# A change to a kernel

A Trainium2 kernel in raw Bass. Each change is traced through the code before it is run; then its result is given, and at the end why.

## The inputs

From the reference program:

~~~python
D_MODEL = 1024
BATCH = 1
SEQ = 128
DEPTH = 1
DEC_BATCH = 1
DEC_SEQ = 512
PAST_LEN = 128
GRID_W = 64
N_HEADS = 6
HEAD_DIM = 64
V_DIM = 2 * HEAD_DIM
ATTN_QK_WIDTH = N_HEADS * 2 * HEAD_DIM
ATTN_V_WIDTH = N_HEADS * V_DIM
N_FOURIER_GROUPS = 4
FOURIER_GROUP_DIM = 64
FOURIER_WIDTH = N_FOURIER_GROUPS * FOURIER_GROUP_DIM
IN_WIDTH = 2 * ATTN_QK_WIDTH + ATTN_V_WIDTH + FOURIER_WIDTH + 2 * D_MODEL
N_EXPERTS = 16
CAPACITY_FACTOR = 2
D_FF = 2816
ROPE_THETA = 10000.0
Q_BLOCK = 128
EPS = 1e-6
SUBLN_EPS = 1e-5
N_MOD = 6
kernel_name = 'hybrid_diffusion_diffattn_fnet_ec'
_drawn_inputs = setup_inputs
def setup_inputs(seed: int = 0) -> dict:
    key = jax.random.key(seed)
    ks = jax.random.split(key, 32)
    f32 = jnp.float32
    nrm = lambda k, shape, s: jax.random.normal(k, shape, f32) * s
    return {
        'x_prompt': nrm(ks[0], (BATCH, SEQ, D_MODEL), 1.0),
        'x_sample': nrm(ks[1], (DEC_BATCH, DEC_SEQ, D_MODEL), 1.0),
        'c': nrm(ks[2], (DEC_BATCH, D_MODEL), 1.0),
        'cache_k': nrm(ks[3], (DEC_BATCH, DEPTH, N_HEADS, PAST_LEN, 2 * HEAD_DIM), 1.0),
        'cache_v': nrm(ks[4], (DEC_BATCH, DEPTH, N_HEADS, PAST_LEN, V_DIM), 1.0),
        'c_ctx': nrm(ks[5], (D_MODEL,), 1.0),
        'w_mod': nrm(ks[6], (DEPTH, D_MODEL, N_MOD * D_MODEL), 0.5 * D_MODEL ** -0.5),
        'b_mod': nrm(ks[7], (DEPTH, N_MOD * D_MODEL), 0.02),
        'g_pre_mix': 1.0 + nrm(ks[8], (DEPTH, D_MODEL), 0.02),
        'g_post_mix': 1.0 + nrm(ks[9], (DEPTH, D_MODEL), 0.02),
        'g_pre_ffn': 1.0 + nrm(ks[10], (DEPTH, D_MODEL), 0.02),
        'g_post_ffn': 1.0 + nrm(ks[11], (DEPTH, D_MODEL), 0.02),
        'w_in': nrm(ks[12], (DEPTH, D_MODEL, IN_WIDTH), D_MODEL ** -0.5),
        'lam_q1': nrm(ks[13], (DEPTH, HEAD_DIM), 0.1),
        'lam_k1': nrm(ks[14], (DEPTH, HEAD_DIM), 0.1),
        'lam_q2': nrm(ks[15], (DEPTH, HEAD_DIM), 0.1),
        'lam_k2': nrm(ks[16], (DEPTH, HEAD_DIM), 0.1),
        'g_subln': 1.0 + nrm(ks[17], (DEPTH, V_DIM), 0.02),
        'w_proj_attn': nrm(ks[18], (DEPTH, ATTN_V_WIDTH, D_MODEL), ATTN_V_WIDTH ** -0.5),
        'w_proj_fourier': nrm(ks[19], (DEPTH, FOURIER_WIDTH, D_MODEL), FOURIER_WIDTH ** -0.5),
        'w_out': nrm(ks[20], (DEPTH, D_MODEL, D_MODEL), D_MODEL ** -0.5),
        'w_router': nrm(ks[21], (DEPTH, D_MODEL, N_EXPERTS), D_MODEL ** -0.5),
        'w_gate': nrm(ks[22], (DEPTH, N_EXPERTS, D_MODEL, D_FF), D_MODEL ** -0.5),
        'w_up': nrm(ks[23], (DEPTH, N_EXPERTS, D_MODEL, D_FF), D_MODEL ** -0.5),
        'w_down': nrm(ks[24], (DEPTH, N_EXPERTS, D_FF, D_MODEL), D_FF ** -0.5),
    }
def setup_inputs(seed=0):
    import zlib
    import numpy as np
    out = dict(_drawn_inputs(seed))
    spreads = {}
    factors = {'g_post_ffn': 8.0, 'lam_k1': 2.902, 'lam_k2': 2.874, 'g_subln': 3.295}
    for name, (base, spread) in spreads.items():
        noise = np.random.default_rng([zlib.crc32(name.encode()), seed]).standard_normal(out[name].shape)
        drawn = base * np.exp(spread * noise) if base else spread * noise
        out[name] = __import__('jax').numpy.asarray(drawn.astype(out[name].dtype))
    for name, factor in factors.items():
        out[name] = (out[name] * factor).astype(out[name].dtype)
    return out
~~~

## The kernel

This version passes the check below. Parts that the changes do not touch are left out, as marked.

~~~python
from contextlib import ExitStack
import math
import numpy as np
import concourse.bass as bass
from concourse import mybir
F32 = mybir.dt.float32
F32R = mybir.dt.float32r
U32 = mybir.dt.uint32
I32 = mybir.dt.int32
ALU = mybir.AluOpType
ACT = mybir.ActivationFunctionType
AXX = mybir.AxisListType.X
P = 128
D = 1024
KD = D // P
LAT = 512
CTX = 128
TOK = LAT + CTX
NT = TOK // P
NL = LAT // P
H = 6
DH = 64
QKV = H * 2 * DH
HALF = QKV // 2
FW = 256
FD = 64
KEYS = P + LAT + CTX
E_ = 16
# ... lines 29 to 32 left out
CL = 2 * LAT // E_
# ... lines 34 to 39 stand in the diff
SUB_EPS = 1e-5
# ... lines 41 to 45 left out
def constants():
    tok = np.arange(LAT)
    half = DH // 4
# ... lines 49 to 52 left out
    rope = np.stack([cos.reshape(LAT, DH), sin.reshape(LAT, DH)], 1)
    def dft(n):
        a = 2 * np.pi * (np.outer(np.arange(n), np.arange(n)) % n) / n
        return np.cos(a), np.sin(a)
    def seq(n):
        c, s = dft(n)
# ... lines 59 to 71 stand in the diff
        def at(name, off, shape, dt=F32):
            return nc.alloc_sbuf_tensor_at(name, shape, dt, offset=SB0 + off)
        def sem(name):
            return ctx.enter_context(nc.semaphore(name))
        ps = ctx.enter_context(nc.psum_tensor("ps", [P, 8, 512], F32))
# ... lines 77 to 80 left out
        d_ring = [at(f"d_ring{i}", D0 + i * 4096, [P, D]) for i in range(DR)]
# ... lines 82 to 89 stand in the diff
        xn = at("xn", 52224, [P, NT, D])
# ... lines 91 to 96 stand in the diff
        dftc = at("dftc", 124928, [P, 2, CTX])
        chan = at("chan", 125952, [P, 256])
        w_pa = at("w_pa", 93184, [P, H, D])
        w_pf = at("w_pf", 117760, [P, 2, D])
        rope = at("rope", 126976, [P, NL, 2, DH])
        zr = [at(f"zr{i}", 129024 + i * 1536, [P, HALF]) for i in range(3)]
        zt = at("zt", 133632, [P, HALF])
# ... lines 104 to 110 left out
        row = [at(f"row{i}", B0 + 8192 + i * 4096, [P, D]) for i in range(2)]
        h2T = [at(f"h2T{i}", B0 + 16384 + i * 4096, [P, KD, P]) for i in range(2)]
        fin = at("fin", 0, [P, NT, D])
# ... lines 114 to 121 stand in the diff
        pr = [at(f"pr{i}", 126976 + i * 2560, [P, TOK]) for i in range(3)] + [at("pr3", M0, [P, TOK])]
        am = [at(f"am{i}", M0 + 2560 * (1 + i), [P, TOK]) for i in range(2)]
        aT = [at(f"aT{i}", M0 + 2560 * (3 + i), [P, TOK]) for i in range(2)]
        on = [at(f"on{i}", M0 + 12800 + 512 * i, [P, P]) for i in range(2)]
# ... lines 126 to 137 left out
        hid = at("hid", E0 + 11776, [CT, 256])
# ... lines 139 to 142 left out
        w_hi = at("w_hi", E0 + 22528, [P, WB, 2, 512], F32R)
        w_lo = at("w_lo", E0 + 22528 + WB * 4096, [P, WB, 2, 512], F32R)
        work = at("work", E0 + 22528, [E_, LAT])
# ... lines 146 to 160 stand in the diff
        mhalf = small("mhalf", [P, 1])
        gsub = small("gsub", [P, 1])
        ssx, rsx = small("ssx", [P, NT]), small("rsx", [P, NT])
        ssy, rsy = small("ssy", [P, NT]), small("rsy", [P, NT])
        ss2, rs2 = small("ss2", [P, NT]), small("rs2", [P, NT])
        lsum, lexp, nlam = small("lsum", [P, 2]), small("lexp", [P, 2]), small("nlam", [P, 1])
        lneg, lden, lrec = small("lneg", [P, NT]), small("lden", [P, NT]), small("lrec", [P, NT])
        aff = [small(f"aff{i}", [P, E_]) for i in range(2)]
        work_c = small("work_c", [E_, CTX])
        idxT = small("idxT", [CT, E_], I32)
        gT = small("gT", [CT, E_])
        idx_g, idx_s = small("idx_g", [CT, 1], I32), small("idx_s", [CT, 1], I32)
# ... lines 173 to 188 stand in the diff
        t_done, t_ev = sem("t_done"), sem("t_ev")
        nk_stored, nv_stored = sem("nk_stored"), sem("nv_stored")
        g_done, g_ev, fm_done, fm_ev = sem("g_done"), sem("g_ev"), sem("fm_done"), sem("fm_ev")
        s_done, negm_ready, p_ready, a_ready = sem("s_done"), sem("negm_ready"), sem("p_ready"), sem("a_ready")
        aT_done, aT_ev, pv_done, o_sq, on_ready, oT_done, oT_ev = (
            sem(n) for n in ("aT_done", "aT_ev", "pv_done", "o_sq", "on_ready", "oT_done", "oT_ev"))
        mg_done, sig_done, mg_ev = sem("mg_done"), sem("sig_done"), sem("mg_ev")
        gg_done, gg_ev = sem("gg_done"), sem("gg_ev")
        y_done, y_sq, y_used, x1_ready, x1_sq, x2_ready, x2_T = (
            sem(n) for n in ("y_done", "y_sq", "y_used", "x1_ready", "x1_sq", "x2_ready", "x2_T"))
        h2_a, h2_v, lg_done, lneg_ready, lexp_ready, aff_ready, affT_done, affT_used = (
            sem(n) for n in ("h2_a", "h2_v", "lg_done", "lneg_ready", "lexp_ready", "aff_ready", "affT_done", "affT_used"))
        x2_stored = [sem(f"x2_stored{i}") for i in range(2)]
        top_ready, topT_done, idx_ready = sem("top_ready"), sem("topT_done"), sem("idx_ready")
# ... lines 203 to 208 left out
        idxg_set, idxs_set, gathered, scattered = (
            sem(n) for n in ("idxg_set", "idxs_set", "gathered", "scattered"))
        pool_turn = sem("pool_turn")
        xeT_done, xeT_ev, sil_ready, hid_ready, hidT_done, yr_ready = (
            sem(n) for n in ("xeT_done", "xeT_ev", "sil_ready", "hid_ready", "hidT_done", "yr_ready"))
        ld_fin = [sem(f"ld_fin{t}") for t in range(NT)]
        gg2_done, gg2_ev, f_sq, f_ready, out_stored = (
            sem(n) for n in ("gg2_done", "gg2_ev", "f_sq", "f_ready", "out_stored"))
        o_rows = sem("o_rows")
        x_rs, o_rs, y_rs, x1_rs, f_rs = (sem(n) for n in ("x_rs", "o_rs", "y_rs", "x1_rs", "f_rs"))
# ... lines 219 to 240 stand in the diff
        items = [(h, t) for h in range(H) for t in range(NT)]
# ... lines 242 to 252 stand in the diff
                return gu
# ... lines 254 to 279 left out
        def unit_src(unit):
            kind, s, q = unit
            if kind == "d":
                return d_ring[(2 * s + q) % DR][:, :]
# ... lines 284 to 331 stand in the diff
                    c0 = 3 * QKV + FW + g * D + j * 256
                    sp.dma_start(gate_w[j][:, g, :, :],
                                 w_in[:, c0:c0 + 256].rearrange("(k p) n -> p k n", p=P)).then_inc(ld_gate[j], 16)
            sp.wait_ge(mg_done, 8)
            sp.dma_start(wo_sb[:, :, :], w_out.rearrange("(k p) n -> p k n", p=P)).then_inc(ld_wo, 16)
# ... lines 337 to 380 left out
            for t in range(NT):
                sp.wait_ge(f_ready, t + 1)
                dst = y_prompt[0] if t == NL else y_sample[0, t * P:(t + 1) * P]
# ... lines 384 to 388 left out
        def _(pool):
            steps = [0]
            def link(ins):
                steps[0] += 1
                ins.then_inc(p_chain, 1)
                pool.wait_ge(p_chain, steps[0])
            def rstd(out, ss, n, eps):
# ... lines 396 to 401 stand in the diff
                pool.wait_ge(x_sq, i + 1)
                rstd(rsx[:, t:t + 1], ssx[:, t:t + 1], D, EPS).then_inc(x_rs, 1)
            for t in range(NT):
                pool.dma_start(ysum_dram[t * P:(t + 1) * P, :], zero[:, :]).then_inc(scattered, 16)
# ... lines 406 to 461 left out
            pool.wait_ge(scattered, 16 * (NT + E_))
            for t in range(NT):
                pool.wait_ge(f_sq, t + 1)
                rstd(rsx[:, t:t + 1], ssx[:, t:t + 1], D, EPS).then_inc(f_rs, 1)
        @block.tensor
# ... lines 467 to 538 stand in the diff
                    if g >= 3:
                        pe.wait_ge(g_ev, g - 2)
                    mm(ps[:, 4 + g % 3, 0:256], fT[:, c, t * P:(t + 1) * P], chan[:, :], True, True).then_inc(g_done, 1)
                    g += 1
            pe.wait_ge(g_ev, 2 * NT)
            wait_unit(pe, len(UNITS) - 1)
# ... lines 545 to 572 left out
            def trans_a(i):
                h, t = items[i]
                n = 1 if t == NL else 5
                pe.wait_ge(a_ready, i + 1)
                if i >= 1:
# ... lines 578 to 584 stand in the diff
                pe.wait_ge(aT_ev, i + 1)
# ... lines 586 to 588 left out
                for j, s in enumerate(slots):
                    last = mm(ps[:, 6, 0:P], aT[i % 2][:, j * P:(j + 1) * P],
                              vr[:, s, h * P:(h + 1) * P], j == 0, j == len(slots) - 1)
                last.then_inc(pv_done, 1)
            def trans_o(i):
# ... lines 594 to 600 stand in the diff
                if 2 <= i < NITEM + 2:
# ... lines 602 to 608 left out
            for m in range(KD):
                if m % 2 == 0:
                    pe.wait_ge(ld_gate[m // 2], 32)
                cols = slice((m % 2) * P, (m % 2 + 1) * P)
# ... lines 613 to 625 left out
            pe.wait_ge(mg_ev, 2 * KD)
# ... lines 627 to 633 stand in the diff
            def out_proj(i):
                t = TILES[i]
                if i == 0:
                    pe.wait_ge(ld_wo, 16)
# ... lines 638 to 645 left out
            def x2_T_(i):
                pe.wait_ge(x2_ready, i + 1)
                if i >= 1:
                    pe.wait_ge(h2_a, i)
# ... lines 650 to 656 stand in the diff
                    pe.wait_ge(ld_wr, 16)
# ... lines 658 to 664 left out
            def aff_T(i):
                t = TILES[i]
                pe.wait_ge(aff_ready, i + 1)
# ... lines 668 to 674 stand in the diff
                if 1 <= i < NT + 1:
                    x2_T_(i - 1)
                if 2 <= i < NT + 2:
                    router(i - 2)
# ... lines 679 to 686 stand in the diff
                pe.wait_ge(w_hi_ready, unit_no(e, n) + 1)
# ... lines 688 to 703 left out
            def hid_T(e, s):
                pe.wait_ge(hid_ready, val(e, NS, s + 1))
# ... lines 706 to 712 stand in the diff
# ... lines 713 to 718 left out
            def tokens_T(e):
                pe.wait_ge(gathered, val(e, 16, 16))
                if not is_first(e):
# ... lines 722 to 728 stand in the diff
# ... lines 729 to 762 left out
# ... lines 763 to 822 stand in the diff
            for c in range(2):
                act.wait_ge(fm_done, c + 3)
                act.activation(fmT[:, c, LAT:TOK], ps[:, 2 + c, 0:CTX], ACT.Copy).then_inc(fm_ev, 1)
            def exps(i):
                w = CTX if items[i][1] == NL else P + LAT
                for c in range(2):
# ... lines 829 to 833 left out
                    act.activation(pr[n % 4][:, 0:w], ps[:, b:b + 2, :].rearrange("p b n -> p (b n)")[:, 0:w], ACT.Exp,
                                   bias=negm[:, n:n + 1], accum_out=psumr[:, n:n + 1]).then_inc(p_ready, 1)
# ... lines 836 to 991 left out
        def _(dve):
            steps = [0]
            def link(ins):
# ... lines 995 to 1046 stand in the diff
                                  cos, ALU.mult)
# ... lines 1048 to 1052 left out
                for x in range(2):
                    last = dve.tensor_tensor(t5[:, :, :, x, :], b5[:, :, :, 1 - x, :],
# ... lines 1055 to 1066 stand in the diff
                    dve.tensor_copy(Gs[:, t, c, :], ps[:, 4 + g % 3, 0:256]).then_inc(g_ev, 1)
# ... lines 1068 to 1237 left out
            for t in range(NT):
# ... lines 1239 to 1241 left out
                dve.tensor_tensor(fout[:, t, :], fout[:, t, :], x1[:, t, :], ALU.add).then_inc(f_ready, 1)
_INS = ["x_prompt", "x_sample", "c", "cache_k", "cache_v", "c_ctx", "w_mod", "b_mod", "g_pre_mix", "g_post_mix",
# ... lines 1244 to 1246 left out
def kernel(**inputs):
    import concourse.bacc as _bacc
# ... lines 1249 to 1257 stand in the diff
    outs = [nc.dram_tensor(f"out_{i}", s, F32, kind="ExternalOutput").ap() for i, s in enumerate(_OUTS)]
# ... lines 1259 to 1261 left out
~~~

## The check

Each version is built for the chip and then run in the instruction-level simulator with its race detector on. The run must end, and the outputs must be finite and agree with the reference within bounds. A version can fail by a data race, a semaphore race, a deadlock, NaN or inf, wrong values, a read of memory that it has not written, or a refusal by the build. The simulator fills memory that was never written with NaN and refuses most reads of bytes that still belong to an earlier tile.

## Change 1, to the kernel above

~~~diff
--- before.py
+++ after.py
@@ -34,6 +34,7 @@
 CC = 2 * CTX // E_
 CT = CL + CC
 NMOD = 6
+NMB = NMOD * D // 512
 GRID_W = 64
 LAM_INIT = 0.8 - 0.6 * math.exp(-0.3 * 0)
 EPS = 1e-6
@@ -59,13 +60,31 @@
         return np.stack([c, s], 1) / math.sqrt(n * FD)
     c, s = dft(FD)
     chan = np.concatenate([np.kron(np.eye(2), c), np.kron(np.eye(2), -s)], 1)
-    return {"rope": rope, "dftl": seq(LAT), "dftc": seq(CTX), "chan": chan, "eye": np.eye(P)}
+    rope = rope.reshape(NL, P, 2 * DH).transpose(1, 0, 2)
+    return {"rope": rope, "dftl": seq(LAT), "dftc": seq(CTX), "chan": chan}
+def small_columns(i):
+    def col(v):
+        return np.asarray(v, dtype=np.float32).reshape(-1, P).T
+    lam = np.concatenate([np.asarray(i[n])[0] for n in ("lam_q1", "lam_k1", "lam_q2", "lam_k2")])
+    parts = [np.eye(P, dtype=np.float32)]
+    parts += [col(i[n]) for n in ("b_mod", "g_pre_mix", "g_post_mix", "g_pre_ffn", "g_post_ffn", "c", "c_ctx", "g_subln")]
+    parts += [np.zeros((P, 3), np.float32), np.tile(lam, (P, 1))]
+    return np.concatenate(parts, 1)
+def router_blocks(w_router):
+    return np.asarray(w_router)[0].reshape(KD, P, E_).transpose(1, 0, 2).reshape(P, KD * E_)
+def cached_keys(cache_k):
+    return np.asarray(cache_k)[0, 0].transpose(2, 0, 1)
+def cached_values(cache_v):
+    return np.asarray(cache_v)[0, 0].transpose(1, 0, 2).reshape(P, QKV)
 def gate_up_blocks(w_gate, w_up):
     both = np.stack([np.asarray(w_gate)[0], np.asarray(w_up)[0]])
     both = both.reshape(2, E_, 2, KD // 2, P, NS, 256).transpose(1, 5, 2, 4, 3, 0, 6)
     return np.ascontiguousarray(both).reshape(E_, NCH, P, 2048)
+def modulation_blocks(w_mod):
+    blocks = np.asarray(w_mod)[0].reshape(KD, P, NMB, 512).transpose(2, 1, 0, 3)
+    return np.ascontiguousarray(blocks).reshape(NMB, P, KD * 512)
 def program(nc, a, o):
-    w_mod, w_in, w_out = a["w_mod"][0], a["w_in"][0], a["w_out"][0]
+    w_mod, w_in, w_out = a["w_mod_blocks"], a["w_in"][0], a["w_out"][0]
     w_gu, w_down = a["w_gu"], a["w_down"][0]
     y_prompt, y_sample, new_k, new_v = o
     with ExitStack() as ctx:
@@ -82,8 +101,7 @@
         RING = D0 + DR * 4096
         x1 = at("x1", RING, [P, NT, D])
         E0 = RING + NT * D * 4
-        zero = at("zero", 0, [P, D])
-        lamv = at("lamv", 4096, [P, 4, DH])
+        zero = at("zero", 98304, [P, D])
         qT = at("qT", 0, [P, H, TOK])
         kT = at("kT", 15360, [P, H, KEYS])
         vr = at("vr", 33792, [P, 6, QKV])
@@ -91,6 +109,8 @@
         oT = at("oT", 52224, [P, H, TOK])
         fmT = at("fmT", 67584, [P, 2, TOK])
         hT = at("hT", 72704, [P, KD, TOK])
+        mrow1 = [at(f"mrow1_{i}", 46080 + i * 2048, [P, 512]) for i in range(2)]
+        mrow2 = [at(f"mrow2_{i}", 52224 + i * 2048, [P, 512]) for i in range(2)]
         fT = at("fT", 93184, [P, 2, TOK])
         Gs = at("Gs", 98304, [P, NT, 2, 256])
         dftl = at("dftl", 108544, [P, NL, 2, LAT])
@@ -114,8 +134,7 @@
         fout = at("fout", 20480, [P, NT, D])
         ggrow2 = at("ggrow2", 40960, [P, 2, D])
         slab = [at(f"slab{i}", E0 + i * 16384, [P, KD, 512]) for i in range(3)]
-        prow = at("prow", E0 + 49152, [97, P])
-        ck_rows = at("ck_rows", E0 + 49152 + 512, [P, QKV])
+        slab_x = at("slab_x", 0, [P, KD, 512])
         wo_sb = at("wo_sb", E0, [P, KD, D])
         M0 = E0 + 32768
         mT = at("mT", M0, [P, KD, TOK])
@@ -146,15 +165,15 @@
         topv = at("topv", E0 + 24576, [E_, CT])
         topi = at("topi", E0 + 24896, [E_, CT], U32)
         topf = at("topf", E0 + 25216, [E_, CT])
-        S0 = [E0 + 53248]
+        S0 = [E0 + 50688]
         def small(name, shape, dt=F32):
             off = S0[0]
             S0[0] += (int(np.prod(shape[1:])) * 4 + 31) // 32 * 32
             return at(name, off, shape, dt)
-        ident = small("ident", [P, P])
+        par = small("par", [P, 484])
+        ident, pT, lamv = par[:, 0:P], par[:, P:P + 97], par[:, P + 100:P + 356]
+        sil_w = small("sil_w", [P, KD, 32])
         w_r = small("w_r", [P, KD, E_])
-        pT = small("pT", [P, 97])
-        sil_c = small("sil_c", [P, 2, KD])
         modT = small("modT", [P, NMOD * KD, 2])
         A1, A2 = small("A1", [P, 2, KD]), small("A2", [P, 2, KD])
         GG1, GG2 = small("GG1", [P, 2, KD]), small("GG2", [P, 2, KD])
@@ -173,16 +192,18 @@
         assert SB0 + S0[0] <= 229344, S0[0]
         G_PRE_MIX, G_POST_MIX, G_PRE_FFN, G_POST_FFN, C_COL = 48, 56, 64, 72, 80
         SH1, SC1, GT1, SH2, SC2, GT2 = (KD * i for i in range(NMOD))
-        ld_eye, ld_par, ld_lam, ld_tab, ld_cache, ld_dft, ld_wr, ld_wp, ld_wo = (
-            sem(n) for n in ("ld_eye", "ld_par", "ld_lam", "ld_tab", "ld_cache", "ld_dft", "ld_wr", "ld_wp", "ld_wo"))
+        ld_par, ld_tab, ld_cache, ld_dft, ld_wr, ld_wp, ld_wo = (
+            sem(n) for n in ("ld_par", "ld_tab", "ld_cache", "ld_dft", "ld_wr", "ld_wp", "ld_wo"))
         ld_x = [sem(f"ld_x{t}") for t in range(NT)]
         ld_slab = [sem(f"ld_slab{i}") for i in range(3)]
+        ld_slab_x = sem("ld_slab_x")
         ld_gate = [sem(f"ld_gate{i}") for i in range(4)]
-        par_T, par_ready, silu_ready = sem("par_T"), sem("par_ready"), sem("silu_ready")
+        silu_ready = sem("silu_ready")
         x_sq, xn_ready = sem("x_sq"), sem("xn_ready")
         lam_sum, lam_exp, lam_ready = sem("lam_sum"), sem("lam_exp"), sem("lam_ready")
         zero_set = sem("zero_set")
         xT_lat, xT_ctx = sem("xT_lat"), sem("xT_ctx")
+        sil_zero, mrow_done, mrow_ready, mod_summed = (sem(n) for n in ("sil_zero", "mrow_done", "mrow_ready", "mod_summed"))
         mod_done, mod1_ready, mod2_ready = sem("mod_done"), sem("mod1_ready"), sem("mod2_ready")
         h_even, h_odd = sem("h_even"), sem("h_odd")
         z_done, z_act, z_dve = sem("z_done"), sem("z_act"), sem("z_dve")
@@ -219,22 +240,39 @@
         p_chain = sem("p_chain")
         v_chain = sem("v_chain")
         x_mul, x_add = sem("x_mul"), sem("x_add")
-        MOD1 = [(w_mod, 512 * i, 512) for i in range(4)]
-        MOD2 = [(w_mod, 512 * i, 512) for i in range(4, 12)]
+        N_M1 = 4
         INP = [(w_in, 3 * QKV, FW), (w_in, QKV, HALF), (w_in, QKV + HALF, HALF), (w_in, 0, HALF), (w_in, HALF, HALF),
                (w_in, 2 * QKV, HALF), (w_in, 2 * QKV + HALF, HALF)]
-        SLABS = MOD1 + INP + MOD2
-        N_IN, N_MOD2 = len(MOD1), len(MOD1) + len(INP)
-        UNITS = [("f", N_IN, c, t) for c in range(2) for t in (0, NL)]
+        FLOW = [("mod", i) for i in range(N_M1)]
+        left = list(range(N_M1, NMB))
+        for n, many in enumerate((0, 1, 1, 2, 2, 2, 0)):
+            FLOW += [("in", n)] + [("mod", left.pop(0)) for _ in range(many)]
+        assert not left
+        def slab_no(kind, i):
+            n = FLOW.index((kind, i))
+            return n if n < N_M1 - 1 else n - 1
+        def slab_of(kind, i):
+            return slab_x if (kind, i) == ("mod", N_M1 - 1) else slab[slab_no(kind, i) % 3]
+        UNITS = [("f", 0, c, t) for t in (0, NL) for c in range(2)]
         for n, kind in enumerate("kkqqvv"):
-            UNITS += [(kind, N_IN + 1 + n, n % 2, t) for t in range(NT)]
+            UNITS += [(kind, 1 + n, n % 2, t) for t in range(NT)]
+        def bank(u):
+            return (6, 7, 4, 5)[u] if u < 4 else u % 4
         ev_of, counts = [], {"a": 0, "v": 0}
         for kind, _, _, t in UNITS:
             who = "v" if kind in "qk" and t < NL else "a"
             counts[who] += 1
             ev_of.append((who, counts[who]))
         QK = [u for u, x in enumerate(UNITS) if x[0] in "qk"]
-        NTR = len(QK) + 2
+        MOD_AT, MOD_T_AT = {}, {}
+        behind, slot = 0, 0
+        for kind, i in FLOW[N_M1:]:
+            if kind == "in":
+                behind, slot = max(u for u, x in enumerate(UNITS) if x[1] == i), 0
+            else:
+                MOD_AT[behind + slot] = [i]
+                MOD_T_AT[behind + slot + 1] = [i]
+                slot += 1
         def wait_unit(eng, u):
             who, n = ev_of[u]
             eng.wait_ge(z_act if who == "a" else z_dve, n)
@@ -242,11 +280,11 @@
         TILES = [NL] + list(range(NL))
         def cond(t):
             return 1 if t == NL else 0
-        def slab_multiplied(eng, n):
-            if N_IN <= n < N_MOD2:
-                eng.wait_ge(z_done, max(u for u, x in enumerate(UNITS) if x[1] == n) + 1)
+        def slab_multiplied(eng, kind, i):
+            if kind == "in":
+                eng.wait_ge(z_done, max(u for u, x in enumerate(UNITS) if x[1] == i) + 1)
             else:
-                eng.wait_ge(mod_done, n + 1 if n < N_IN else n + 1 - len(INP))
+                eng.wait_ge(mrow_done, i + 1)
         def step_units(s):
             gu = [("gu", s, q) for q in range(KD // 2)]
             if s == 0:
@@ -284,48 +322,52 @@
             return gu_ring[:, (2 * s + q // 2) % GUR, q % 2, :]
         def unit_dst(buf, slot):
             return buf[:, slot, :, :].rearrange("p a n -> p (a n)")
-        def loaded(eng, n):
-            eng.wait_ge(ld_slab[n % 3], 16 * (n // 3 + 1))
+        def loaded(eng, kind, i):
+            if (kind, i) == ("mod", N_M1 - 1):
+                eng.wait_ge(ld_slab_x, 16)
+            else:
+                n = slab_no(kind, i)
+                eng.wait_ge(ld_slab[n % 3], 16 * (n // 3 + 1))
         block = ctx.enter_context(nc.Block())
         @block.sync
         def _(sp):
-            sp.dma_start(ident[:, :], a["eye"]).then_inc(ld_eye, 16)
+            sp.dma_start(par[:, :], a["small"]).then_inc(ld_par, 16)
             for t in TILES:
                 src = a["x_prompt"][0] if t == NL else a["x_sample"][0, t * P:(t + 1) * P]
                 sp.dma_start(x1[:, t, :], src).then_inc(ld_x[t], 16)
-            par = [(a["b_mod"], 0, 48), (a["g_pre_mix"], 48, 8), (a["g_post_mix"], 56, 8), (a["g_pre_ffn"], 64, 8),
-                   (a["g_post_ffn"], 72, 8), (a["c"], 80, 8)]
-            for v, r, n in par:
-                sp.dma_start(prow[r:r + n, :], v.rearrange("o (k p) -> (o k) p", p=P)).then_inc(ld_par, 16)
-            sp.dma_start(prow[88:96, :], a["c_ctx"].rearrange("(k p) -> k p", p=P)).then_inc(ld_par, 16)
-            sp.dma_start(prow[96:97, :], a["g_subln"]).then_inc(ld_par, 16)
-            def load_slab(n):
-                w, c0, cols = SLABS[n]
+            def load_slab(kind, i):
+                if (kind, i) == ("mod", N_M1 - 1):
+                    sp.dma_start(slab_x[:, :, :].rearrange("p k n -> p (k n)"), w_mod[i]).then_inc(ld_slab_x, 16)
+                    return
+                n = slab_no(kind, i)
                 if n >= 3:
-                    slab_multiplied(sp, n - 3)
-                sp.dma_start(slab[n % 3][:, :, 0:cols],
-                             w[:, c0:c0 + cols].rearrange("(k p) n -> p k n", p=P)).then_inc(ld_slab[n % 3], 16)
-            for n in range(3):
-                load_slab(n)
-            for i, name in enumerate(("lam_q1", "lam_k1", "lam_q2", "lam_k2")):
-                sp.dma_start(lamv[:, i, :], a[name].to_broadcast([P, DH])).then_inc(ld_lam, 16)
-            sp.dma_start(rope[:, :, :, :], a["rope"].rearrange("(t p) c d -> p t c d", p=P)).then_inc(ld_tab, 16)
-            sp.dma_start(w_r[:, :, :], a["w_router"][0].rearrange("(k p) e -> p k e", p=P)).then_inc(ld_wr, 16)
-            sp.dma_start(ck_rows[:, :].rearrange("p (h d) -> p h d", h=H),
-                         a["cache_k"][0, 0].rearrange("h s d -> s h d")).then_inc(ld_cache, 16)
-            sp.dma_start(vr[:, 0, :].rearrange("p (h d) -> p h d", h=H),
-                         a["cache_v"][0, 0].rearrange("h s d -> s h d")).then_inc(ld_cache, 16)
+                    slab_multiplied(sp, *next(x for x in FLOW if x != ("mod", N_M1 - 1) and slab_no(*x) == n - 3))
+                if kind == "mod":
+                    sp.dma_start(slab[n % 3][:, :, :].rearrange("p k n -> p (k n)"), w_mod[i]).then_inc(ld_slab[n % 3], 16)
+                else:
+                    w, c0, cols = INP[i]
+                    sp.dma_start(slab[n % 3][:, :, 0:cols],
+                                 w[:, c0:c0 + cols].rearrange("(k p) n -> p k n", p=P)).then_inc(ld_slab[n % 3], 16)
+            for x in FLOW[:N_M1]:
+                load_slab(*x)
+            sp.dma_start(rope[:, :, :, :].rearrange("p t c d -> p t (c d)"), a["rope"]).then_inc(ld_tab, 16)
+            for x in FLOW[N_M1:N_M1 + 3]:
+                load_slab(*x)
+            slab_multiplied(sp, "mod", N_M1 - 1)
+            sp.dma_start(kT[:, :, 0:P], a["ck"]).then_inc(ld_cache, 16)
+            sp.dma_start(vr[:, 0, :], a["cv"]).then_inc(ld_cache, 16)
+            sp.dma_start(w_r[:, :, :].rearrange("p k e -> p (k e)"), a["w_r"]).then_inc(ld_wr, 16)
             sp.dma_start(dftl[:, :, :, :], a["dftl"].rearrange("(t p) c n -> p t c n", p=P)).then_inc(ld_dft, 16)
             sp.dma_start(dftc[:, :, :], a["dftc"]).then_inc(ld_dft, 16)
             sp.dma_start(chan[:, :], a["chan"]).then_inc(ld_dft, 16)
-            for n in range(3, len(SLABS)):
-                load_slab(n)
+            for x in FLOW[N_M1 + 3:]:
+                load_slab(*x)
             sp.wait_ge(fm_done, 4)
             sp.dma_start(w_pa[:, :, :], a["w_proj_attn"][0].rearrange("(h p) n -> p h n", p=P)).then_inc(ld_wp, 16)
             sp.dma_start(w_pf[:, :, :], a["w_proj_fourier"][0].rearrange("(h p) n -> p h n", p=P)).then_inc(ld_wp, 16)
             for j in range(4):
                 if j == 0:
-                    slab_multiplied(sp, len(SLABS) - 1)
+                    slab_multiplied(sp, *FLOW[-1])
                 if j == 1:
                     sp.wait_ge(pv_done, NITEM)
                 for g in range(2):
@@ -396,6 +438,7 @@
                 link(pool.tensor_scalar(out, ss, 1.0 / n, eps, ALU.mult, ALU.add))
                 return pool.tensor_tensor(out, out, mhalf[:, :], ALU.pow)
             pool.memset(mhalf[:, :], -0.5).then_inc(zero_set, 1)
+            pool.memset(sil_w[:, :, :], 0.0).then_inc(sil_zero, 1)
             pool.memset(zero[:, :], 0.0).then_inc(zero_set, 1)
             pool.wait_ge(zero_set, 2)
             for i, t in enumerate(TILES):
@@ -467,72 +510,104 @@
         def _(pe):
             def mm(out, lhsT, rhs, first, last, **kw):
                 return pe.matmul(out, lhsT, rhs, start=first, stop=last, **kw)
-            pe.wait_ge(ld_eye, 16)
-            pe.wait_ge(ld_par, 16 * 8)
-            pe.transpose(ps[:, 7, 384:384 + 97], prow[:, :], ident[0:97, 0:97]).then_inc(par_T, 1)
             def x_lat(k):
                 for t in range(NL):
-                    last = pe.transpose(ps[:, k % 4, t * P:(t + 1) * P], xn[:, t, k * P:(k + 1) * P], ident[:, :])
+                    last = pe.transpose(ps[:, k % 4, t * P:(t + 1) * P], xn[:, t, k * P:(k + 1) * P], ident)
                 last.then_inc(xT_lat, 1)
             pe.wait_ge(xn_ready, NT)
             for k in range(4):
                 x_lat(k)
+            def mod_rows(i):
+                loaded(pe, "mod", i)
+                if i >= 2:
+                    pe.wait_ge(mrow_ready, i - 1)
+                if i >= N_M1 + 2:
+                    pe.wait_ge(mod_summed, i - 1)
+                for k0 in range(0, KD, 4):
+                    for j in range(4):
+                        last = mm(ps[32 * j:32 * j + 32, 6 + i % 2, :], sil_w[:, k0 + j, :], slab_of("mod", i)[:, k0 + j, :],
+                                  k0 == 0, k0 > 0)
+                last.then_inc(mrow_done, 1)
+            def mod_T(i):
+                mrow = (mrow1 if i < N_M1 else mrow2)[i % 2]
+                pe.wait_ge(mrow_ready, i + 1)
+                if 2 <= i < N_M1:
+                    pe.wait_ge(mod_summed, i - 1)
+                for m in range(4):
+                    last = pe.transpose(ps[:, (4 if i < N_M1 else 6) + i % 2, m * P:(m + 1) * P],
+                                        mrow[:, m * P:(m + 1) * P], ident)
+                last.then_inc(mod_done, 1)
+            pe.wait_ge(silu_ready, 1)
+            for i in range(N_M1):
+                mod_rows(i)
+                if i >= 1:
+                    mod_T(i - 1)
+            mod_T(N_M1 - 1)
+            pe.wait_ge(mod_summed, N_M1)
             for k in range(KD):
                 last = pe.transpose(ps[:, 4 + k // 4, (k % 4) * P:(k % 4 + 1) * P], xn[:, NL, k * P:(k + 1) * P],
-                                    ident[:, :])
+                                    ident)
             last.then_inc(xT_ctx, 1)
-            def modulation(n, m0):
-                loaded(pe, n)
-                for m in range(4):
-                    for k in range(KD):
-                        c = 256 + 2 * (m0 + m)
-                        last = mm(ps[:, 7, c:c + 2], slab[n % 3][:, k, m * P:(m + 1) * P], sil_c[:, :, k],
-                                  k == 0, k == KD - 1)
-                last.then_inc(mod_done, 1)
-            pe.wait_ge(silu_ready, 1)
-            for n in range(4):
-                modulation(n, 4 * n)
+            def h_part(k):
+                pe.wait_ge(h_even if k % 2 == 0 else h_odd, k // 2 + 1)
+            def f_part(c, k, c0, c1):
+                return mm(ps[:, bank(c if c0 == 0 else 2 + c), 0:c1 - c0], slab_of("in", 0)[:, k, c * P:(c + 1) * P],
+                          hT[:, k, c0:c1], k == 0, k == KD - 1)
+            loaded(pe, "in", 0)
+            for k in range(4):
+                h_part(k)
+                f_part(0, k, 0, LAT)
             for k in range(4, KD):
-                pe.wait_ge(h_even if k % 2 == 0 else h_odd, (k - 4) // 2 + 2)
                 x_lat(k)
+            for k in range(4):
+                f_part(1, k, 0, LAT)
+            for k in range(4, KD):
+                h_part(k)
+                last = f_part(0, k, 0, LAT)
+            last.then_inc(z_done, 1)
+            for k in range(4, KD):
+                last = f_part(1, k, 0, LAT)
+            last.then_inc(z_done, 1)
             pe.wait_ge(h_even, KD // 2 + 1)
             pe.wait_ge(h_odd, KD // 2 + 1)
+            for c in range(2):
+                for k in range(KD):
+                    last = f_part(c, k, LAT, TOK)
+                last.then_inc(z_done, 1)
             def transposes(j):
                 b = ps[:, 4 + j % 2, 0:HALF]
                 if j >= 2:
                     pe.wait_ge(t_ev, j - 1)
-                if j < len(QK):
-                    wait_unit(pe, QK[j])
-                    src = zr[j % 3][:, :]
                 else:
-                    pe.wait_ge(ld_cache, 32)
-                    src = ck_rows[:, (j - len(QK)) * HALF:(j - len(QK) + 1) * HALF]
+                    wait_unit(pe, 2 + j)
+                wait_unit(pe, QK[j])
+                src = zr[j % 3][:, :]
                 for h in range(3):
-                    last = pe.transpose(b[:, h * P:(h + 1) * P], src[:, h * P:(h + 1) * P], ident[:, :])
+                    last = pe.transpose(b[:, h * P:(h + 1) * P], src[:, h * P:(h + 1) * P], ident)
                 last.then_inc(t_done, 1)
             for u, (kind, n, half, t) in enumerate(UNITS):
-                if u == 0 or UNITS[u - 1][1] != n:
-                    loaded(pe, n)
-                if u >= 4:
+                if u < 4:
+                    continue
+                if UNITS[u - 1][1] != n:
+                    loaded(pe, "in", n)
+                if u >= 8:
                     wait_unit(pe, u - 4)
                 for k in range(KD):
-                    if kind == "f":
-                        c0, c1 = (0, LAT) if t < NL else (LAT, TOK)
-                        last = mm(ps[:, u % 4, 0:c1 - c0], slab[n % 3][:, k, half * P:(half + 1) * P],
-                                  hT[:, k, c0:c1], k == 0, k == KD - 1)
-                    else:
-                        last = mm(ps[:, u % 4, 0:HALF], hT[:, k, t * P:(t + 1) * P], slab[n % 3][:, k, 0:HALF],
-                                  k == 0, k == KD - 1)
+                    last = mm(ps[:, bank(u), 0:HALF], hT[:, k, t * P:(t + 1) * P], slab_of("in", n)[:, k, 0:HALF],
+                              k == 0, k == KD - 1)
                 last.then_inc(z_done, 1)
                 if u - 1 in QK:
                     transposes(QK.index(u - 1))
-            for j in range(len(QK), NTR):
-                transposes(j)
-            for i in range(8):
-                modulation(N_MOD2 + i, 16 + 4 * i)
+                for i in MOD_T_AT.get(u, ()):
+                    mod_T(i)
+                for i in MOD_AT.get(u, ()):
+                    if i == N_M1:
+                        wait_unit(pe, 1)
+                    mod_rows(i)
+            pe.wait_ge(ld_cache, 32)
             pe.wait_ge(ld_dft, 48)
             wait_unit(pe, 3)
-            pe.wait_ge(t_ev, NTR)
+            pe.wait_ge(mod_summed, NMB)
             g = 0
             for t in range(NT):
                 for c in range(2):
@@ -578,7 +653,7 @@
                     pe.wait_ge(aT_ev, i)
                 for j in range(n):
                     dst = ps[:, 4, j * P:(j + 1) * P] if j < 4 else ps[:, 5, 0:P]
-                    last = pe.transpose(dst, am[i % 2][:, j * P:(j + 1) * P], ident[:, :])
+                    last = pe.transpose(dst, am[i % 2][:, j * P:(j + 1) * P], ident)
                 last.then_inc(aT_done, 1)
             def pv(i):
                 h, t = items[i]
@@ -594,7 +669,7 @@
                 pe.wait_ge(on_ready, i + 1)
                 if i >= 1:
                     pe.wait_ge(oT_ev, i)
-                pe.transpose(ps[:, 7, 0:P], on[i % 2][:, :], ident[:, :]).then_inc(oT_done, 1)
+                pe.transpose(ps[:, 7, 0:P], on[i % 2][:, :], ident).then_inc(oT_done, 1)
             for i in range(NITEM + 5):
                 if i < NITEM:
                     scores(i)
@@ -627,7 +702,7 @@
             for c in range(2):
                 for k in range(KD):
                     last = pe.transpose(ps[:, 2 * c + k // 4, (k % 4) * P:(k % 4 + 1) * P],
-                                        GG1[:, c, k:k + 1].to_broadcast([P, P]), ident[:, :])
+                                        GG1[:, c, k:k + 1].to_broadcast([P, P]), ident)
                     if k == 0 and c == 0:
                         last.then_inc(mixer_gone, 1)
             last.then_inc(gg_done, 1)
@@ -650,7 +725,7 @@
                     pe.wait_ge(h2_v, i)
                 for k in range(KD):
                     last = pe.transpose(ps[:, 4 + k // 4, (k % 4) * P:(k % 4 + 1) * P],
-                                        row[i % 2][:, k * P:(k + 1) * P], ident[:, :])
+                                        row[i % 2][:, k * P:(k + 1) * P], ident)
                 last.then_inc(x2_T, 1)
             def router(i):
                 if i == 0:
@@ -668,7 +743,7 @@
                 if i == 1:
                     pe.wait_ge(affT_used, 1)
                 dst = ps[0:E_, 7, 0:P] if t == NL else ps[0:E_, 7, t * P:(t + 1) * P]
-                pe.transpose(dst, aff[i % 2][:, :], ident[:, :]).then_inc(affT_done, 1)
+                pe.transpose(dst, aff[i % 2][:, :], ident).then_inc(affT_done, 1)
             for i in range(NT + 3):
                 if i < NT:
                     out_proj(i)
@@ -679,8 +754,8 @@
                 if i >= 3:
                     aff_T(i - 3)
             pe.wait_ge(top_ready, 1)
-            pe.transpose(ps[0:CT, 5, 0:E_], topf[:, :], ident[0:E_, 0:E_])
-            pe.transpose(ps[0:CT, 5, E_:2 * E_], topv[:, :], ident[0:E_, 0:E_]).then_inc(topT_done, 1)
+            pe.transpose(ps[0:CT, 5, 0:E_], topf[:, :], par[0:E_, 0:E_])
+            pe.transpose(ps[0:CT, 5, E_:2 * E_], topv[:, :], par[0:E_, 0:E_]).then_inc(topT_done, 1)
             pe.wait_ge(idx_ready, 1)
             def split_product(e, n, out, lhs, first, last_):
                 slot = unit_slot(e, n)
@@ -706,7 +781,7 @@
                 if s >= 1 or not is_first(e):
                     pe.wait_ge(hT_lo_ready, val(e, NS, s))
                 for f in range(2):
-                    last = pe.transpose(ps[:, 7, f * CT:(f + 1) * CT], hid[:, f * P:(f + 1) * P], ident[0:CT, 0:CT])
+                    last = pe.transpose(ps[:, 7, f * CT:(f + 1) * CT], hid[:, f * P:(f + 1) * P], par[0:CT, 0:CT])
                 last.then_inc(hidT_done, 1)
             def down(e, s, f, at_):
                 if f == 0:
@@ -722,7 +797,7 @@
                     pe.wait_ge(x_mul, val(e, 2, 0))
                 for k in range(KD):
                     last = pe.transpose(ps[:, 3 + k // 4, (k % 4) * CT:(k % 4 + 1) * CT], xe[:, k * P:(k + 1) * P],
-                                        ident[0:CT, 0:CT])
+                                        par[0:CT, 0:CT])
                 last.then_inc(xeT_done, 1)
             def before(e):
                 return (e[0], e[1] - 1)
@@ -763,60 +838,64 @@
             for c in range(2):
                 for k in range(KD):
                     last = pe.transpose(ps[:, 2 * c + k // 4, (k % 4) * P:(k % 4 + 1) * P],
-                                        GG2[:, c, k:k + 1].to_broadcast([P, P]), ident[:, :])
+                                        GG2[:, c, k:k + 1].to_broadcast([P, P]), ident)
             last.then_inc(gg2_done, 1)
         @block.scalar
         def _(act):
+            act.wait_ge(ld_par, 16)
+            act.wait_ge(sil_zero, 1)
+            act.activation(sil_w[:, :, 0:2].rearrange("p k c -> p c k"),
+                           pT[:, C_COL:C_COL + 16].rearrange("p (c k) -> p c k", c=2), ACT.Silu).then_inc(silu_ready, 1)
             for t in TILES:
                 act.wait_ge(ld_x[t], 16)
                 act.activation(xn[:, t, :], x1[:, t, :], ACT.Square, accum_out=ssx[:, t:t + 1]).then_inc(x_sq, 1)
-            act.wait_ge(par_ready, 1)
-            act.activation(sil_c[:, :, :], pT[:, C_COL:C_COL + 16].rearrange("p (c k) -> p c k", c=2),
-                           ACT.Silu).then_inc(silu_ready, 1)
-            act.wait_ge(lam_sum, 2)
-            act.activation(lexp[:, :], lsum[:, :], ACT.Exp).then_inc(lam_exp, 1)
+            def mod_copy(i):
+                act.wait_ge(mrow_done, i + 1)
+                if i >= 2:
+                    act.wait_ge(mod_done, i - 1)
+                mrow = (mrow1 if i < N_M1 else mrow2)[i % 2]
+                act.activation(mrow[:, :], ps[:, 6 + i % 2, :], ACT.Copy).then_inc(mrow_ready, 1)
+            for i in range(N_M1):
+                mod_copy(i)
             act.wait_ge(mod1_ready, 1)
+            for k in range(1, KD, 2):
+                act.wait_ge(xT_lat, k + 1)
+                act.activation(hT[:, k, 0:LAT], ps[:, k % 4, :], ACT.Identity, bias=modT[:, SH1 + k, 0:1],
+                               scale=A1[:, 0, k:k + 1]).then_inc(h_odd, 1)
             act.wait_ge(xT_ctx, 1)
             for k in range(4, KD):
                 last = act.activation(hT[:, k, LAT:TOK], ps[:, 4 + k // 4, (k % 4) * P:(k % 4 + 1) * P], ACT.Identity,
                                       bias=modT[:, SH1 + k, 1:2], scale=A1[:, 1, k:k + 1])
             last.then_inc(h_odd, 1)
-            for k in range(1, KD, 2):
-                act.wait_ge(xT_lat, k + 1)
-                act.activation(hT[:, k, 0:LAT], ps[:, k % 4, :], ACT.Identity, bias=modT[:, SH1 + k, 0:1],
-                               scale=A1[:, 0, k:k + 1]).then_inc(h_odd, 1)
+            act.wait_ge(lam_sum, 2)
+            act.activation(lexp[:, :], lsum[:, :], ACT.Exp).then_inc(lam_exp, 1)
             def t_copy(j):
                 act.wait_ge(t_done, j + 1)
                 b = ps[:, 4 + j % 2, 0:HALF].rearrange("p (h t) -> p h t", h=3)
-                if j >= len(QK):
-                    h0 = 3 * (j - len(QK))
-                    act.activation(kT[:, h0:h0 + 3, 0:P], b, ACT.Copy).then_inc(t_ev, 1)
-                    return
                 kind, _, half, t = UNITS[QK[j]]
                 h0 = 3 * half
                 if kind == "q":
                     act.activation(qT[:, h0:h0 + 3, t * P:(t + 1) * P], b, ACT.Copy, scale=DH ** -0.5).then_inc(t_ev, 1)
                 else:
                     act.activation(kT[:, h0:h0 + 3, P + t * P:2 * P + t * P], b, ACT.Copy).then_inc(t_ev, 1)
-            act.wait_ge(scattered, 16 * NT)
             for u, (kind, n, half, t) in enumerate(UNITS):
                 if kind == "f" or kind == "v" or t == NL:
                     act.wait_ge(z_done, u + 1)
                 if kind == "f":
                     c0, c1 = (0, LAT) if t < NL else (LAT, TOK)
-                    act.activation(fT[:, half, c0:c1], ps[:, u % 4, 0:c1 - c0], ACT.Copy).then_inc(z_act, 1)
+                    act.activation(fT[:, half, c0:c1], ps[:, bank(u), 0:c1 - c0], ACT.Copy).then_inc(z_act, 1)
                 elif kind == "v":
-                    act.activation(vr[:, t + 1, half * HALF:(half + 1) * HALF], ps[:, u % 4, 0:HALF],
+                    act.activation(vr[:, t + 1, half * HALF:(half + 1) * HALF], ps[:, bank(u), 0:HALF],
                                    ACT.Copy).then_inc(z_act, 1)
                 elif t == NL:
                     j = QK.index(u)
                     if j >= 3:
                         act.wait_ge(t_done, j - 2)
-                    act.activation(zr[j % 3][:, :], ps[:, u % 4, 0:HALF], ACT.Copy).then_inc(z_act, 1)
+                    act.activation(zr[j % 3][:, :], ps[:, bank(u), 0:HALF], ACT.Copy).then_inc(z_act, 1)
                 if u - 1 in QK:
                     t_copy(QK.index(u - 1))
-            for j in range(len(QK), NTR):
-                t_copy(j)
+                for i in MOD_AT.get(u, ()):
+                    mod_copy(i)
             for c in range(2):
                 act.wait_ge(fm_done, c + 1)
                 act.activation(fmT[:, c, 0:LAT], ps[:, c, :], ACT.Copy).then_inc(fm_ev, 1)
@@ -995,52 +1074,53 @@
                 steps[0] += 1
                 ins.then_inc(v_chain, 1)
                 dve.wait_ge(v_chain, steps[0])
-            dve.wait_ge(par_T, 1)
-            dve.tensor_copy(pT[:, :], ps[:, 7, 384:384 + 97]).then_inc(par_ready, 1)
             for t in TILES:
                 dve.wait_ge(x_rs, TILES.index(t) + 1)
                 dve.tensor_scalar(xn[:, t, :], x1[:, t, :], rsx[:, t:t + 1], None, ALU.mult).then_inc(xn_ready, 1)
-            dve.wait_ge(par_ready, 1)
+            dve.wait_ge(ld_par, 16)
             dve.tensor_scalar(gsub[:, :], pT[:, 96:97], 1.0 - LAM_INIT, None, ALU.mult)
-            dve.wait_ge(ld_lam, 64)
             for i in range(2):
-                dve.tensor_tensor_reduce(zt[:, DH * i:DH * (i + 1)], lamv[:, 2 * i, :], lamv[:, 2 * i + 1, :], 1.0, 0.0,
+                dve.tensor_tensor_reduce(zt[:, DH * i:DH * (i + 1)], lamv[:, 2 * i * DH:(2 * i + 1) * DH],
+                                         lamv[:, (2 * i + 1) * DH:(2 * i + 2) * DH], 1.0, 0.0,
                                          ALU.mult, ALU.add, lsum[:, i:i + 1]).then_inc(lam_sum, 1)
-            dve.wait_ge(lam_exp, 1)
-            dve.tensor_scalar(nlam[:, :], lexp[:, 1:2], lexp[:, 0:1], LAM_INIT, ALU.subtract, ALU.subtract)
             def gain(out, col, gcol, plus):
                 for c in range(2):
                     last = dve.scalar_tensor_tensor(out[:, c, :], modT[:, col:col + KD, c], plus,
                                                     pT[:, gcol:gcol + KD], ALU.add, ALU.mult)
                 return last
-            def mod_copy(m0, m1):
-                return dve.tensor_tensor(modT[:, m0:m1, :],
-                                         ps[:, 7, 256 + 2 * m0:256 + 2 * m1].rearrange("p (m c) -> p m c", c=2),
+            def mod_sum(i):
+                dve.wait_ge(mod_done, i + 1)
+                parts = ps[:, (4 if i < N_M1 else 6) + i % 2, :].rearrange("p (m j x) -> p m x j", m=4, j=4)
+                dve.tensor_reduce(modT[:, 4 * i:4 * i + 4, :], parts[:, :, 0:2, :], AXX, ALU.add).then_inc(mod_summed, 1)
+            def mod_bias(m0, m1):
+                return dve.tensor_tensor(modT[:, m0:m1, :], modT[:, m0:m1, :],
                                          pT[:, m0:m1].unsqueeze(2).to_broadcast([P, m1 - m0, 2]), ALU.add)
-            dve.wait_ge(mod_done, 4)
-            link(mod_copy(0, 2 * KD))
+            for i in range(N_M1):
+                mod_sum(i)
+            dve.wait_ge(mod_summed, N_M1)
+            link(mod_bias(0, 2 * KD))
             gain(A1, SC1, G_PRE_MIX, 1.0).then_inc(mod1_ready, 1)
             dve.wait_ge(mod1_ready, 1)
+            for k in range(0, KD, 2):
+                dve.wait_ge(xT_lat, k + 1)
+                dve.tensor_scalar(hT[:, k, 0:LAT], ps[:, k % 4, :], A1[:, 0, k:k + 1], modT[:, SH1 + k, 0:1],
+                                  ALU.mult, ALU.add).then_inc(h_even, 1)
             dve.wait_ge(xT_ctx, 1)
             for k in range(4):
                 last = dve.tensor_scalar(hT[:, k, LAT:TOK], ps[:, 4 + k // 4, (k % 4) * P:(k % 4 + 1) * P],
                                          A1[:, 1, k:k + 1], modT[:, SH1 + k, 1:2], ALU.mult, ALU.add)
             last.then_inc(h_even, 1)
-            for k in range(0, KD, 2):
-                dve.wait_ge(xT_lat, k + 1)
-                dve.tensor_scalar(hT[:, k, 0:LAT], ps[:, k % 4, :], A1[:, 0, k:k + 1], modT[:, SH1 + k, 0:1],
-                                  ALU.mult, ALU.add).then_inc(h_even, 1)
+            dve.wait_ge(lam_exp, 1)
+            dve.tensor_scalar(nlam[:, :], lexp[:, 1:2], lexp[:, 0:1], LAM_INIT, ALU.subtract, ALU.subtract)
             dve.wait_ge(ld_tab, 16)
-            for j, u in enumerate(QK):
+            def rotate(j, u):
                 kind, n, half, t = UNITS[u]
-                if t == NL:
-                    continue
                 dve.wait_ge(z_done, u + 1)
                 if j >= 3:
                     dve.wait_ge(t_done, j - 2)
                     if UNITS[QK[j - 3]][0] == "k" and UNITS[QK[j - 3]][3] == NL:
                         dve.wait_ge(nk_stored, 16 * ((j - 3) // NT + 1))
-                b = ps[:, u % 4, 0:HALF]
+                b = ps[:, bank(u), 0:HALF]
                 z = zr[j % 3]
                 cos = rope[:, t, 0, :].unsqueeze(1).to_broadcast([P, 6, DH])
                 dve.tensor_tensor(z[:, :].rearrange("p (g d) -> p g d", d=DH), b.rearrange("p (g d) -> p g d", d=DH),
@@ -1055,12 +1135,18 @@
                                              s4[:, :, x, :].unsqueeze(1).to_broadcast([P, 6, 2, DH // 4]), ALU.mult)
                 link(last)
                 dve.tensor_tensor(z[:, :], z[:, :], zt[:, :], ALU.add).then_inc(z_dve, 1)
-            dve.wait_ge(mod_done, 12)
-            link(mod_copy(2 * KD, NMOD * KD))
+            for u, (kind, n, half, t) in enumerate(UNITS):
+                if u in QK and t < NL:
+                    rotate(QK.index(u), u)
+                for i in MOD_T_AT.get(u, ()):
+                    mod_sum(i)
+            dve.wait_ge(mod_summed, NMB)
+            link(mod_bias(2 * KD, NMOD * KD))
             gain(A2, SC2, G_PRE_FFN, 1.0)
             gain(GG1, GT1, G_POST_MIX, 0.0)
             gain(GG2, GT2, G_POST_FFN, 0.0).then_inc(mod2_ready, 1)
             g = 0
+            dve.wait_ge(scattered, 16 * NT)
             for t in range(NT):
                 for c in range(2):
                     dve.wait_ge(g_done, g + 1)
@@ -1249,9 +1335,16 @@
     from concourse.bass_utils import run_bass_kernel_spmd as _run
     nc = _bacc.Bacc("TRN2", target_bir_lowering=False, num_devices=1)
     arrays, aps = {}, {}
-    given = {n: np.ascontiguousarray(inputs[n]) for n in _INS if n not in ("w_gate", "w_up")}
+    given = {n: np.ascontiguousarray(inputs[n]) for n in _INS if n in ("x_prompt", "x_sample", "w_in", "w_proj_attn",
+                                                                       "w_proj_fourier", "w_out", "w_down")}
+    given["small"] = small_columns(inputs)
+    given["w_r"] = router_blocks(inputs["w_router"])
+    given["ck"] = cached_keys(inputs["cache_k"])
+    given["cv"] = cached_values(inputs["cache_v"])
+    given["w_mod_blocks"] = modulation_blocks(inputs["w_mod"])
     given["w_gu"] = gate_up_blocks(inputs["w_gate"], inputs["w_up"])
     given.update({n: np.ascontiguousarray(v, dtype=np.float32) for n, v in constants().items()})
+    given = {n: np.ascontiguousarray(v, dtype=np.float32) for n, v in given.items()}
     for name, v in given.items():
         arrays[f"in_{name}"] = v
         aps[name] = nc.dram_tensor(f"in_{name}", v.shape, F32, kind="ExternalInput").ap()
~~~

### Trace

1. Hunks in order.
 - `NMB` = 12 modulation blocks. New host helpers pack `small` (484 columns), `w_r`, `ck`, `cv` and `w_mod_blocks`.
 - `zero` moves from 0 to 98304. `lamv`, `prow` and `ck_rows` go; `mrow1`, `mrow2` and `slab_x` are new.
 - `S0` moves from `E0 + 53248` to `E0 + 50688`. `par` replaces `ident`, `pT` and `lamv`; `sil_w` replaces `sil_c`.
 - Semaphores: `ld_eye`, `ld_lam`, `par_T`, `par_ready` go; `ld_slab_x`, `sil_zero`, `mrow_done`, `mrow_ready`, `mod_summed` come.
 - `FLOW`, `bank`, `MOD_AT`, `MOD_T_AT` order slabs and units. Sync, PE, ACT and DVE are rewritten for row-form modulation in banks 6/7, and early transposes in 4/5.
 - Every `ident[...]` that stays becomes `ident` or a slice of `par`. The entry function passes the packed arrays.

2. Parameter packing. `small_columns` gives 128 + 48 + 4*8 + 8 + 8 + 1 + 3 + 256 = 484 columns. `pT = par[:, P:P + 97]` starts at b_mod; `C_COL` = 80 gives c, 88 c_ctx, 96 g_subln. `lamv` begins at P + 100 = 228, after the three zero columns. All match. Who orders the first PE read of `ident`? ACT waits `ld_par`, then raises `x_sq`; Pool raises `x_rs`, DVE `xn_ready`, and PE waits `xn_ready` NT. Closed by that chain.

3. Modulation arithmetic. `sil_w` is zeroed by Pool (`sil_zero`), and ACT then writes columns 0:2. Each `mm` has M = 32 and writes `ps[32*j:32*j+32, 6 + i % 2, :]`, two k values per j (k0 = 0 and 4). The four groups share a bank but lie in four quadrants. The Trainium skill's PSUM page says groups in different quadrants of one bank are independent, so each `first` clears only its own quadrant. After `mod_T`, column m*128 + 32j + x holds partial j of condition x. `parts[:, :, 0:2, :]` reduced over j fills `modT[:, 4i:4i+4, :]`. Correct.

4. Early rows and banks. For i = 2, `mod_rows` waits `mrow_ready` 1, so bank 6 has been copied. `mod_T(2)` waits `mod_summed` 1, so bank 4 has been read. ACT's copy 2 waits `mod_done` 1 before rewriting `mrow1[0]`. PE waits `mod_summed` 4 before `xT_ctx` uses banks 4 and 5. `f_part` for latents uses 6 and 7 after `mod_T(3)` waited `mrow_ready` 4. The context parts use 4 and 5 after `h_even` 5 and `h_odd` 5 (four latent increments plus one context increment each). `x_lat(4..7)` reuses banks 0..3 after `h_part(0..3)`. Closed.

5. Interleaved rows. `FLOW` puts blocks 4 @ u=8, 5 @ 13, 6 @ 18, 7 @ 19, 8 @ 23, 9 @ 24, 10 @ 28, 11 @ 29; transposes come one unit later. At i = 4 PE does `wait_unit(pe, 1)`, freeing 6 and 7 from the f units. At i = 6 it waits `mrow_ready` 5 and `mod_summed` 5, so block 4's rows and transposes have been consumed. Does a slab wait close a cycle? At u = 19 PE needs `("in", 4)`, whose predecessor by three is `("in", 3)`, finished at u = 18. `mod 8` replaces `mod 6`, also multiplied at 18. No cycle. `transposes(0)` and `(1)` wait units 2 and 3, the occupants of banks 4 and 5. The later g products wait `mod_summed` 12 before bank 6.

6. Low addresses. `slab_x` spans 0..16384, over `qT` and the first 1024 bytes of `kT`. The `ck` load waits `mrow_done` 4, and ACT passed the same wait in `mod_copy(3)` before any q or k copy. `mrow1` (46080..50176) lies over `vr` slots 4 and 5, written only by the v units. `mrow2` (52224..56320) is `xn` tile 0; `mod_copy(4)` waits `mrow_done` 5, after every `x_lat` and the context transposes on PE, whose matmuls complete in program order per the Trainium skill's TensorE page. `zero` (98304..102400) lies under `Gs`; DVE waits `scattered` 16*NT before the first `Gs` write. Closed.

7. High addresses. What ended at the old start `E0 + 53248`? `prow` and `ck_rows` ended at E0 + 49152 + 512 + 3072 = E0 + 52736, and they are removed. But `mT = at("mT", M0, [P, KD, TOK])` is unchanged with `M0 = E0 + 32768`. It takes 8 * 640 * 4 = 20480 bytes, so it ends at E0 + 53248, exactly the old start. The new start, E0 + 50688 = M0 + 17920, is the first byte of `mT[:, 7, :]`.
 `par` occupies 1936 bytes (1952 reserved), E0 + 50688..52624. `ident` is its first 512 bytes, the same as `mT[:, 7, 0:128]`; `pT` and `lamv` follow inside the same slice, and `sil_w` is hit in its first 608 bytes.

8. Is that slice really written, and `ident` read afterwards? The merge loop runs `for m in range(KD)` and PE waits `mg_ev` 2 * KD = 16, so m = 7 is included. The evacuation lines themselves are left out, but `mT` is a full [P, KD, TOK] buffer and the count says two evacuations per m. Right after the wait, PE runs `pe.transpose(..., GG1[:, c, k:k + 1].to_broadcast([P, P]), ident)`. Later come the `row`, `aff`, `topf`, `topv`, `xe`, `hid` and `GG2` transposes. No line reloads `par`: its only DMA is the first on the sync queue.

9. Would it show as a race? PE's attention transposes read `ident` before the merge products in PE order, and the evacuation follows `mg_done`. The GG1 transposes follow `mg_ev`. The `pT` and `sil_w` readers ran long before. The accesses on the printed lines are ordered and all bytes written, so neither a race nor an unwritten read is shown. The Trainium skill states that a PE transpose computes `out = in.T @ identity`. With merged activations for latent tokens 0..127 in place of the identity, the GG1 rows become a gain times column sums of `mT[:, 7, 0:128]`: finite, but wrong.

10. Consequences. The GG1 rows scale the mixer output into `x1`, so the residual is wrong for every token. The normalised rows, affinities and routing indices also pass through the spoiled matrix. Mangled indices could make a gather leave its table; its bounds handling is in left-out lines. Values are finite up to there, so numeric disagreement is the likelier form.

11. Space. The small area starts 2560 bytes lower. It grows by 1952 + 1024 - (512 + 416 + 64) = 1984 bytes, so its end drops by 576 and the assert holds. The lower start that makes room is what puts `par` under `mT`.

12. Weighing. The synchronisation of the rows, slabs and banks closes. The overlap of `par` with `mT[:, 7, :]` is met on every schedule, at the first transpose after the merge. The forecast is finite outputs that differ from the reference; less likely are an out-of-range gather index or a transpose model that disregards its identity values.

Verdict before the run: it gives wrong values (chance of passing: 6 in 100).

### Result

The version read memory that it had not written, or went out of bounds.

~~~text
RuntimeError: Attempt to read data for sbuf tensor par_146 (id: 103) accessed memory that's potentially conflicting with
  - mT_106 (line 92, 
~~~

## Trying a fix

Step 7 found this: `par_146` is the tile at `E0 + 50688`, and `mT_106` is the buffer ending at `E0 + 53248`. The message is cut after "(line 92,". A repair can move lasting tables above `mT` while leaving `sil_w` and `lamv`, both used early, below it.

~~~diff
--- before.py
+++ after.py
@@ -166,12 +166,13 @@
         topi = at("topi", E0 + 24896, [E_, CT], U32)
         topf = at("topf", E0 + 25216, [E_, CT])
-        S0 = [E0 + 50688]
+        S0 = [E0 + 53248]
         def small(name, shape, dt=F32):
             off = S0[0]
             S0[0] += (int(np.prod(shape[1:])) * 4 + 31) // 32 * 32
             return at(name, off, shape, dt)
-        par = small("par", [P, 484])
-        ident, pT, lamv = par[:, 0:P], par[:, P:P + 97], par[:, P + 100:P + 356]
-        sil_w = small("sil_w", [P, KD, 32])
+        par = small("par", [P, 228])
+        ident, pT = par[:, 0:P], par[:, P:P + 97]
+        sil_w = at("sil_w", E0 + 50688, [P, KD, 32])
+        lamv = at("lamv", E0 + 51712, [P, 4 * DH])
         w_r = small("w_r", [P, KD, E_])
         modT = small("modT", [P, NMOD * KD, 2])
@@ -332,5 +333,6 @@
         @block.sync
         def _(sp):
-            sp.dma_start(par[:, :], a["small"]).then_inc(ld_par, 16)
+            sp.dma_start(par[:, :], a["small"][:, 0:228]).then_inc(ld_par, 16)
+            sp.dma_start(lamv[:, :], a["small"][:, 228:484]).then_inc(ld_par, 16)
             for t in TILES:
                 src = a["x_prompt"][0] if t == NL else a["x_sample"][0, t * P:(t + 1) * P]
@@ -843,5 +845,5 @@
         @block.scalar
         def _(act):
-            act.wait_ge(ld_par, 16)
+            act.wait_ge(ld_par, 32)
             act.wait_ge(sil_zero, 1)
             act.activation(sil_w[:, :, 0:2].rearrange("p k c -> p c k"),
@@ -1078,5 +1080,5 @@
                 dve.wait_ge(x_rs, TILES.index(t) + 1)
                 dve.tensor_scalar(xn[:, t, :], x1[:, t, :], rsx[:, t:t + 1], None, ALU.mult).then_inc(xn_ready, 1)
-            dve.wait_ge(ld_par, 16)
+            dve.wait_ge(ld_par, 32)
             dve.tensor_scalar(gsub[:, :], pT[:, 96:97], 1.0 - LAM_INIT, None, ALU.mult)
             for i in range(2):
~~~

`par` now begins where `mT` ends and reserves 928 bytes against the 992 of the removed tiles, so the small area ends 64 bytes below its original end. `sil_w` and `lamv` fill `E0 + 50688` to `E0 + 52736`, above the slabs, and are last read before the merge. Both waits count the two loads as 32. The remaining risks are a left-out tile in that window and a later fault that the stopped run hid; a pass is likely. Chance of passing: 85 in 100.

The patched version passed the check.

The pass confirms that lasting tables clear of `mT` end the refusal; the patched version was not run on a chip. It cures the fault, giving up only the single packed load; the Silu now also waits for `lamv`, which it does not read.

The cause's "leaving `sil_w` and `lamv`, both used early, below it" is false: `E0 + 50688` to `E0 + 52736` lies inside `mT`'s bytes. Leaving them there saves space; the message does not require it.

## Why change 1 failed

The check's own text decides: the simulator refuses most reads of bytes that belong to another tile. No DMA loads `ident` again after the merge fills `mT`. The refused read is likely one of the GG1 transposes, since the message names no instruction.

A chip would be harmed: the identity is gone, and the Trainium skill's TensorE page gives a transpose as `in.T @ identity`. In the first kernel, starting the small area exactly at `mT`'s end protected `ident`.

The trace in hindsight. Steps 7 and 8 reached the cause, and their numbers recount correctly. Step 9 went wrong in predicting how the check meets it: "The accesses on the printed lines are ordered and all bytes written, so neither a race nor an unwritten read is shown." It left out the check's third objection, to a read of bytes that another tile has taken over.

`par` and `mT` are separate `at(...)` tensors on the same bytes, so a read under the name `par` after the merge stops the run before any output is compared. Steps 10 and 12 carried the error on: mangled indices and an output mismatch lie behind that refusal.

Step 9's arithmetic is also only close to what a chip would compute. With `in.T @ identity`, entry j of a GG1 row is the sum over the partitions of each partition's gain times its `mT[:, 7, j]`, not one gain times a column sum. The patched version passed, so the check met no second fault behind the first.

To carry over. When a change moves the start of a long-lived area at fixed offsets, compare it with the end of every buffer that starts below it, including those filled much later. If a later buffer overwrites bytes that are read again under the old name with no load or write under that name between, forecast the simulator's refusal, which meets most such reads, before wrong values.
